# A change to a kernel

A Trainium2 kernel in raw Bass. Each change is traced through the code before it is run; then its result is given, and at the end why.

## The inputs

From the reference program:

~~~python
D_MODEL = 1024
BATCH = 1
SEQ = 256
DEPTH = 1
HEAD_DIM = 64
DIL_GROUPS = ((128, 1), (512, 4), (2048, 16))
N_DIL_GROUPS = 3
A_HEADS_PER_GROUP = 4
A_HEADS = N_DIL_GROUPS * A_HEADS_PER_GROUP
A_WIDTH = A_HEADS * HEAD_DIM
A_OUT = A_HEADS_PER_GROUP * HEAD_DIM
SB_HEADS = 8
SB_WIDTH = SB_HEADS * HEAD_DIM
BLOCK = 128
ROPE_THETA = 10000.0
MEM_LEN = 256
X_HEADS = 4
X_HEAD_DIM = 128
X_WIDTH = X_HEADS * X_HEAD_DIM
D_FF = ((8 * D_MODEL // 3 + 127) // 128) * 128
CONV_WIDTH = 3
EPS = 1e-6
IN_COLS = 3 * A_WIDTH + 3 * SB_WIDTH + 2 * D_MODEL
DEPTH_2 = 2
CHUNK = 64
D_POOL = D_MODEL // 4
POOL_WINDOWS = (2, 4, 8, 16)
N_POOL_GROUPS = len(POOL_WINDOWS)
POOL_GROUP = D_POOL // N_POOL_GROUPS
D_GMLP = 3 * D_MODEL // 8
GMLP_HEADS = 4
GMLP_HEAD_DIM = D_GMLP // GMLP_HEADS
GMLP_BLOCK = 128
D_CONV = D_MODEL - D_POOL - D_GMLP
CONV_WIDTH_2 = 31
D_MIX = D_POOL + D_GMLP + D_CONV
D_IN = D_POOL + 2 * D_GMLP + 2 * D_CONV
D_FF_2 = 2816
N_EXPERTS = 8
TOP_K = 2
def setup_inputs(seed=0):
    out = dict(first_inputs(seed))
    for name, value in second_inputs(seed + 1).items():
        if name != "x":
            out[name + "_2"] = value
    return out
def setup_inputs(seed=0):
    import zlib
    import numpy as np
    out = dict(_drawn_inputs(seed))
    spreads = {}
    factors = {'b_gate': 8.0,
     'ln_x_g': 4.219,
     'ln_mem_g': 7.967,
     'ln_ffn_g': 6.452,
     'conv_b': 8.0,
     'gm_norm_g_2': 3.542,
     'conv_ln_b_2': 3.648,
     'conv_pw_b_2': 2.989}
    for name, (base, spread) in spreads.items():
        noise = np.random.default_rng([zlib.crc32(name.encode()), seed]).standard_normal(out[name].shape)
        drawn = base * np.exp(spread * noise) if base else spread * noise
        out[name] = __import__('jax').numpy.asarray(drawn.astype(out[name].dtype))
    for name, factor in factors.items():
        out[name] = (out[name] * factor).astype(out[name].dtype)
    return out
~~~

## The kernel

This version passes the check below. Parts that the changes do not touch are left out, as marked.

~~~python
from collections import namedtuple
from contextlib import ExitStack
import numpy as np
import concourse.bass as bass
from concourse import mybir
F = mybir.dt.float32
FR = mybir.dt.float32r
I32 = mybir.dt.int32
ALU = mybir.AluOpType
ACT = mybir.ActivationFunctionType
AX = mybir.AxisListType.X
CAP = 128
SMALL = 64
# ... lines 14 to 28 left out
CCOL = {}
# ... lines 30 to 34 left out
def shape_constants(cap):
# ... lines 36 to 51 left out
        for b, (tb, sb) in enumerate(((0, 0), (1, 0), (1, 1))):
# ... lines 53 to 68 left out
    c["iota"] = np.tile(np.where(p < cap, p, -5000)[None, :], (128, 1))
# ... lines 70 to 72 left out
    c["eidx"] = np.tile(e[None, :] * 1.0, (128, 1))
    return np.concatenate([np.asarray(c[n], np.float32).reshape(128, k) for n, k in CONSTS], axis=1)
EVENTS = (
# ... lines 76 to 82 left out
    "sg sig mixp mix_sum mix_hi mix_lo xadd sq l_turn l_hi l_lo "
    "q xs xs_max xs_exp xs_p xt xt_ev xav "
# ... lines 85 to 91 stand in the diff
GROUPS = {"qk": 2, "va": 2, "va2": 2, "qkb": 2, "vb": 2, "xk": 2, "xv": 2, "ga": 2, "gb": 2, "bra": 8, "brb": 4,
          "wo": 4, "xq": 2, "xo": 4, "ug": 2, "uv": 2, "ud": 4, "mc": 2, "mv": 2, "mu": 2, "ma": 2, "mo0": 4,
# ... lines 94 to 97 left out
    def wait_ge(self, sem, value):
        if self.passed.get(sem.name, 0) < value:
            self.passed[sem.name] = value
            self.e.wait_ge(sem, value)
# ... lines 102 to 105 left out
        self.order, self.at = list(order), 0
    def take(self):
        b = self.order[self.at % len(self.order)]
        self.at += 1
        return b
# ... lines 111 to 121 left out
def program(nc, x, mem, consts, w, out, cap):
    ctx = ExitStack()
    with ctx:
        S = Events(*[ctx.enter_context(nc.semaphore(f"s_{n}")) for n in EVENTS])
        def at(name, shape, off, dt=F):
# ... lines 127 to 143 left out
        X = at("X", [128, 2, 1024], b0)
# ... lines 145 to 204 left out
        py = at("py", [128, 2, 256], ph + 59 * KB)
# ... lines 206 to 216 left out
        rr = at("rr", [128, 512], ph + 15 * KB)
        flag = at("flag", [128, 16], ph + 17 * KB, I32)
        lgT = at("lgT", [128, 256], ph + 12 * KB)
        Pm = at("Pm", [128, 2, 256], ph + 18 * KB, FR)
# ... lines 221 to 223 left out
        yH = at("yH", [128, 1024], ph + 30 * KB, FR)
        yL = at("yL", [128, 1024], ph + 34 * KB, FR)
        sg = [at(f"sg{i}", [128, 512], ph + 38 * KB + 4 * KB * i) for i in range(2)]
        hh = [at(f"hh{i}", [128, 512], ph + 40 * KB + 4 * KB * i) for i in range(2)]
        iota, before, tie, eidx = c2[:, 0:128], c2[:, 128:256], c2[:, 256:320], c2[:, 320:328]
        tie4 = tie.rearrange("p (e j) -> p e j", e=8)
# ... lines 230 to 232 left out
        gate = rr[:, 16:32].rearrange("p (t e) -> p t e", t=2)
        sel = rr[:, 32:48].rearrange("p (t e) -> p t e", t=2)
        pos = rr[:, 48:64].rearrange("p (t e) -> p t e", t=2)
        num, m1, z1 = rr[:, 64:72], rr[:, 72:74], rr[:, 74:76]
        A4 = rr[:, 128:256].rearrange("p (t e j) -> p t e j", t=2, e=8)
        B4 = rr[:, 256:384].rearrange("p (t e j) -> p t e j", t=2, e=8)
        rank, capv, ids = rr[:, 400:407], rr[:, 408:416], rr[:, 416:423]
        hot7 = rr[:, 424:473].rearrange("p (j e) -> p j e", j=7)
        posn = rr[:, 474:488].rearrange("p (t j) -> p t j", t=2)
        gaten = rr[:, 488:502].rearrange("p (t j) -> p t j", t=2)
# ... lines 243 to 248 left out
        PmS = at("PmS", [128, 2, 256], ph + 6 * KB, FR)
# ... lines 250 to 308 left out
            if l == 0:
                add_ffn(w["ffn_wg_2"][0], w["ffn_wu_2"][0], 0, w["ffn_wd_2"][0])
# ... lines 311 to 318 stand in the diff
                    j, i = chunks[c]
                    for name in ("moe_wg_2", "moe_wu_2"):
# ... lines 321 to 349 left out
        def prod(n, g=-1):
            return group_end[n][g]
# ... lines 352 to 382 left out
        def depth(n):
            return 3 if first_wide - 3 <= n < first_moe else 2
        pairs = [[0], [1, 2], [3, 4]]
        ends = [order.index((j, 6)) for j in range(8)]
# ... lines 387 to 400 stand in the diff
            return first_moe + idx + 6 * c + (4 if c < 55 else 0)
# ... lines 402 to 408 stand in the diff
            def slab(c, idx):
                if idx < 4:
                    return main_end + idx + (6 * c - 2 if c else 0)
# ... lines 412 to 424 stand in the diff
        its = [(j, tb) for j in range(4) for tb in range(2)]
        XS = 128.0 ** -0.5
# ... lines 427 to 440 left out
        def tensor(e):
# ... lines 442 to 444 left out
            def claim(b, *by):
                for sem, value in emptied[b]:
                    t.wait_ge(sem, value)
                emptied[b] = by
                return banks[b]
# ... lines 450 to 564 left out
            def attention_a():
                for i in range(len(its) + 2):
# ... lines 567 to 589 left out
                    if i >= 2:
# ... lines 591 to 595 left out
                        pairs = [(g, sb) for g in range(3) for sb in range(tb + 1)]
# ... lines 597 to 928 left out
            def routing():
# ... lines 930 to 940 left out
                mm.then_inc(S.logit, 1)
                b = bank["lg"] = ring.take()
                t.wait_ge(S.route_a, 2)
# ... lines 944 to 946 left out
                mm.then_inc(S.logit, 1)
                b = bank["rank"] = ring.take()
                t.wait_ge(S.route, 2)
                t.wait_ge(S.in_rt, 32)
                o = claim(b, (S.route, 3))
                e.matmul(o[:, 0:8], before, sel[:, 0, :], start=True, stop=True)
                e.matmul(o[:, 8:16], before, sel[:, 1, :], start=True, stop=False)
                e.matmul(o[:, 8:16], ones, sel[:, 0, :], start=False, stop=True).then_inc(S.logit, 1)
                bank["num"] = 0
                o = claim(0, (S.route, 6))
                e.matmul(o[:, 0:8], ones, sel[:, 0, :], start=True, stop=False)
                e.matmul(o[:, 0:8], ones, sel[:, 1, :], start=False, stop=True).then_inc(S.logit, 1)
            def mixture():
# ... lines 960 to 966 stand in the diff
                            o_ = 256 * jj + 128 * tb
# ... lines 968 to 974 stand in the diff
                        for q in range(3):
                            mm = e.transpose(o[:, 128 * q:128 * q + 128],
                                             PmS[:, tb, 64 * q:64 * q + 128].bitcast(F), ident)
                        mm.then_inc(S.pick_turn, 1)
# ... lines 979 to 1003 stand in the diff
                    o_ = 256 * max(j - 1, 0) % 512 + 128 * tb
                    return Pt[((j + 1) // 2) % 2][:, o_:o_ + 128]
                def scatter(j, tb, half):
                    b = bank["out", j, tb, half] = ring.take()
                    if j < 5:
                        t.wait_ge(S.ye_lo, 2 * j + 2)
                        t.wait_ge(S.pt, (j + 1) // 2 + 1)
                        o = claim(b, (S.moe_add, back_no[j, tb, half]))
                        e.matmul(o[:, :], placed(j, tb), yH[:, 512 * half:512 * half + 512], start=True, stop=False)
                        e.matmul(o[:, :], placed(j, tb), yL[:, 512 * half:512 * half + 512], start=False,
                                 stop=True).then_inc(S.scat, 1)
# ... lines 1015 to 1021 stand in the diff
                def turn_hidden(q):
                    j = order[q][0]
# ... lines 1024 to 1029 left out
                def rows_by(n, o, j, s):
                    if j < 5:
                        H, Lo = pieces(n)
                        t.wait_ge(S.lo, cut(n))
                        t.wait_ge(S.xg_hi, eviction((j + 1) // 2, 2 * s + 1, max(j - 1, 0) % 2))
                        t.wait_ge(S.xg_lo, eviction((j + 1) // 2, 2 * s + 1, max(j - 1, 0) % 2))
# ... lines 1036 to 1086 left out
                for c in range(len(order) + 1):
                    if c < len(order):
                        j, i = order[c]
                        for which in range(2):
                            b = bank["gu", c, which] = ring.take()
                            o = claim(b, (S.h if which else S.silu, c + 1))
                            for s in range(2):
# ... lines 1094 to 1103 stand in the diff
                            if i == 2:
                                turn_picks(p)
# ... lines 1106 to 1108 left out
                        if c == 7:
                            t.wait_ge(S.flag, 2)
                            flags["pe"] = e.value_load(flag[0:1, 0:1], min_val=0, max_val=1)
                    if c > 0:
                        for s in range(2):
                            down_by(slab_of(c - 1, 4 + s), c - 1, s)
                            for j, tb, half in back.get((c, s), ()):
# ... lines 1116 to 1133 stand in the diff
                    b = bank["pick again", p] = misc.take()
                    t.wait_ge(S.pick, B.picks(p))
                    o = claim(b, (S.pt, B.pair0 + p + 1))
                    for j in B.pairs[p]:
                        for tb in range(2):
                            o_ = 256 * (j % 2) + 128 * tb
                            mm = e.transpose(o[:, o_:o_ + 128],
                                             Pm[:, tb, 128 * (j % 2):128 * (j % 2) + 128].bitcast(F), ident)
                    mm.then_inc(S.pick_turn, 1)
                def collect(p, n, low):
                    b = bank["xg again", p, n, low] = misc.take()
                    src = tokL if low else tokH
                    width = 128 * len(B.pairs[p])
                    t.wait_ge(S.lrow if low else S.trh, 2 * (n // 2) + 2)
# ... lines 1148 to 1153 left out
                    mm.then_inc(S.gath_lo if low else S.gath_hi, 1)
                def placed(j, tb):
                    o_ = 256 * (j % 2) + 128 * tb
                    return Pt[(B.pair0 + j // 2) % 2][:, o_:o_ + 128]
                def scatter(j, tb, half):
                    b = bank["out again", j, tb, half] = misc.take()
                    t.wait_ge(S.ye_lo, B.y0 + 2 * j + 2)
                    t.wait_ge(S.pt, B.pair0 + j // 2 + 1)
                    o = claim(b, (S.moe_add, B.add0 + 4 * j + 2 * tb + half + 1))
                    e.matmul(o[:, :], placed(j, tb), yH[:, 512 * half:512 * half + 512], start=True, stop=False)
                    e.matmul(o[:, :], placed(j, tb), yL[:, 512 * half:512 * half + 512], start=False,
                             stop=True).then_inc(S.scat, 1)
# ... lines 1166 to 1177 left out
                for c in range(len(B.chunks) + 1):
# ... lines 1179 to 1203 left out
                    if c > 0:
                        q = c - 1
                        j, i = B.chunks[q]
                        for s in range(2):
                            n = B.slab(q, 4 + s)
                            H, Lo = pieces(n)
                            order = [(k, half) for k in range(2) for half in range(2)]
                            if (i, s) == (6, 1):
                                order = [(k, half) for half in range(2) for k in range(2)]
# ... lines 1213 to 1262 left out
        def scalar(e):
            a = Port(e)
            steps, done = [0], [1]
            def step(ins):
                steps[0] += 1
                ins.then_inc(S.act_step, 1)
                return steps[0]
# ... lines 1270 to 1288 left out
            def take(n):
                hi_to(n + depth(n))
# ... lines 1291 to 1518 left out
            def ffn(f):
# ... lines 1520 to 1555 left out
                for i in range(12):
                    G, V = fb[i % 2], fb[2 + i % 2]
                    if i == 3:
                        if f == 0:
                            a.wait_ge(S.xadd, 8)
                            row_load(grow[:, :], w["ln_f_g"], 1024, S.in_grow)
                            c0, width = CCOL["band"]
                            load(band[:, :, :].rearrange("p g t -> p (g t)"), consts[:, c0:c0 + width], S.in_band)
                            layer_loads(0)
                        else:
# ... lines 1566 to 1571 left out
                            c0 = CCOL["iota"][0]
# ... lines 1573 to 1693 left out
            def mixture():
# ... lines 1695 to 1713 left out
                def evict_few(n):
                    a.wait_ge(S.gath_s, n + 1)
                    copy(xgS[:, 2 * n:2 * n + 2, :], banks[bank["xg few", n]][:, :]
                         .rearrange("p (c s) -> p c s", c=2)[:, :, 0:192]).then_inc(S.xgs, 1)
# ... lines 1718 to 1729 left out
                for c in range(len(order) + 1):
                    held = []
                    if c < len(order):
                        j, i = order[c]
                        width = 512 if j < 5 else 256
# ... lines 1735 to 1740 left out
                        a.wait_ge(S.prod, prod(slab_of(c, 1)))
                        if c > 1:
# ... lines 1743 to 1752 stand in the diff
                            if i == 2:
                                turn_picks(p)
                            if 2 <= i <= 5:
                                held.append((p, i - 2))
                        if c == 7:
                            a.wait_ge(S.flag, 2)
                            flags["act"] = e.value_load(flag[0:1, 0:1], min_val=0, max_val=1)
                    if c > 0:
                        j, i = order[c - 1]
# ... lines 1762 to 1768 left out
                        if i == 6 and j < 5:
                            for half in range(2):
                                a.wait_ge(S.prod, prod(n, half))
                                if j > 0:
                                    a.wait_ge(S.scat, back_no[j - 1, 1, 1])
                                copy(yH[:, 512 * half:512 * half + 512], banks[half][:, :]).then_inc(S.ye_hi, 1)
# ... lines 1775 to 1878 left out
        def vector(e):
            v = Port(e)
            steps, roots, done = [0], [0], [1]
            def step(ins):
                steps[0] += 1
                ins.then_inc(S.step, 1)
                return steps[0]
# ... lines 1886 to 1901 left out
            def take(n):
                lo_to(n + depth(n))
# ... lines 1904 to 1908 left out
            def newton(slot, t):
# ... lines 1910 to 1914 left out
                for turn in range(3):
# ... lines 1916 to 1918 left out
                    for tb, (y, d, u) in enumerate(cols):
                        v.wait_ge(S.step, t[tb])
                        ins = e.scalar_tensor_tensor(y, u, 1.5, y, ALU.add, ALU.mult)
# ... lines 1922 to 1926 left out
            def mean_squares(slot, width, eps, sem, first, second):
                t = []
                for tb in range(2):
                    c0 = stat(3, slot, tb)
                    v.wait_ge(sem, first[tb])
                    t.append(step(e.tensor_scalar(c0, c0, -0.5 / width, -0.5 * eps, ALU.mult, ALU.add)))
                for tb in range(2):
                    c0, c1_, d = (stat(q, slot, tb) for q in (3, 4, 5))
# ... lines 1935 to 2191 left out
            def ffn(f):
# ... lines 2193 to 2204 left out
                def opening():
# ... lines 2206 to 2210 left out
                    def back(q):
# ... lines 2212 to 2294 left out
            def mixers(l):
# ... lines 2296 to 2299 left out
                def taps():
                    at = {}
                    order = [(k, 1) for k in range(3)]
                    order += [(k - 3 * (u == 2), u) for k in range(3, 34) for u in (1, 2)]
                    for k, u in order:
                        if k < 31:
                            o, src = co[:, u, :], hc[:, u, 2 + k:258 + k]
                            wk = prm[:, dwc + u + 3 * k:dwc + u + 3 * k + 1]
                            if k == 0:
                                v.wait_ge(S.th, 3 * l + u)
                                ins = e.tensor_scalar(o, src, wk, pcol("conv_dw_b_2", 3 * l + u), ALU.mult, ALU.add)
                            else:
                                v.wait_ge(S.taps, at[u])
                                ins = e.scalar_tensor_tensor(o, src, wk, o, ALU.mult, ALU.add)
# ... lines 2314 to 2411 left out
            def gm_squares(l):
                t = []
                for tb in range(2):
                    c0 = stat(3, 4, tb)
                    v.wait_ge(S.sq_gm, 4 * l + 2 * tb + 1)
                    t.append(step(e.tensor_scalar(c0, c0, -0.5 / 384, -0.5 * EPS, ALU.mult, ALU.add)))
                for tb in range(2):
                    c0, c1_, d = (stat(q, 4, tb) for q in (3, 4, 5))
# ... lines 2420 to 2427 left out
            def routing():
# ... lines 2429 to 2457 left out
                e.scalar_tensor_tensor(rr[:, 48:64], banks[bank["rank"]][:, 0:16], 1000.0, rr[:, 32:48], ALU.add,
                                       ALU.mult).then_inc(S.route, 1)
                v.wait_ge(S.route, 3)
                e.tensor_scalar(rr[:, 48:64], rr[:, 48:64], -1000.0, None, ALU.add).then_inc(S.route, 1)
            def token_low():
                for half, o in enumerate((slice(0, 512), slice(512, 1024))):
                    for tb in range(2):
                        v.wait_ge(S.trh, 2 * half + tb + 1)
                        e.scalar_tensor_tensor(tokL[:, tb, o], scr[:, tb, o], sm[:, tb:tb + 1],
                                               tokH[:, tb, o].bitcast(F), ALU.mult, ALU.subtract).then_inc(S.lrow, 1)
            def gates():
# ... lines 2469 to 2472 left out
                e.tensor_reduce(m1, L, AX, ALU.max, negate=True).then_inc(S.route, 1)
                v.wait_ge(S.route_a, 4)
                s = step(e.tensor_tensor(gate, gate, sel, ALU.mult))
                v.wait_ge(S.step, s)
                s = step(e.tensor_reduce(z1, gate, AX, ALU.add))
# ... lines 2478 to 2480 left out
                for tb in range(2):
                    e.tensor_scalar(gate[:, tb, :], gate[:, tb, :], z1[:, tb:tb + 1], None, ALU.mult)\
                        .then_inc(S.gate, 1)
# ... lines 2484 to 2543 stand in the diff
                    v.wait_ge(S.logit, 1)
                    for jj, j in enumerate(pairs[p]):
# ... lines 2546 to 2548 left out
                        e.tensor_copy(xgL[j % 3][:, 2 * n:2 * n + 2, :], src[:, :, 128 * jj:128 * jj + 128])\
                            .then_inc(S.xg_lo, 1)
                def add_block(j, tb, half):
                    xs = X[:, tb, 512 * half:512 * half + 512]
                    g = gaten[:, tb, j - 1:j] if j else gate[:, tb, 0:1]
                    e.scalar_tensor_tensor(xs, banks[bank["out", j, tb, half]][:, :], g, xs, ALU.mult,
                                           ALU.add).then_inc(S.moe_add, 1)
                def turned_hidden(q):
                    if order[q][0] < 5:
                        v.wait_ge(S.ht_hi, q + 1)
                        e.tensor_tensor(hTL[q % 2][:, :], banks[bank["h", q]][:, :], hTH[q % 2][:, :].bitcast(F),
                                        ALU.subtract).then_inc(S.ht_lo, 1)
                v.wait_ge(S.route, 4)
                v.wait_ge(S.in_rt, 32)
                pick(0)
# ... lines 2564 to 2567 left out
                for c in range(len(order) + 1):
                    held = []
                    if c < len(order):
                        j, i = order[c]
# ... lines 2572 to 2580 stand in the diff
                            lo_to(min(slab_of(c, s) + 2, main_end - 1))
                        v.wait_ge(S.silu, c + 1)
                        v.wait_ge(S.prod, prod(slab_of(c, 3)))
                        if c > 1:
                            v.wait_ge(S.h_turn, c - 1)
                        e.tensor_tensor(hh[c % 2][:, 0:width], sg[c % 2][:, 0:width],
                                        banks[bank["gu", c, 1]][:, 0:width], ALU.mult).then_inc(S.h, 1)
                        if j in (0, 2):
                            p = j // 2 + 1
                            if i == 1:
                                pick(p)
                            if 2 <= i <= 5:
                                held.append((p, i - 2))
                        if c == 7:
                            v.wait_ge(S.flag, 2)
                            flags["dve"] = e.value_load(flag[0:1, 0:1], min_val=0, max_val=1)
                    if c > 0:
                        j, i = order[c - 1]
                        n = slab_of(c - 1, 5)
                        for s in range(2):
# ... lines 2601 to 2603 left out
                            for j_, tb, half in back.get((c, s), ()):
                                v.wait_ge(S.scat, back_no[j_, tb, half])
                                add_block(j_, tb, half)
                            if s == 0 and c == len(order) - 1:
                                turned_hidden(c)
                        if i == 6 and j < 5:
                            for half in range(2):
                                o = slice(512 * half, 512 * half + 512)
                                v.wait_ge(S.ye_hi, 2 * j + half + 1)
# ... lines 2613 to 2620 stand in the diff
                        v.wait_ge(S.gath_lo, 4 * (B.pair0 + p))
                    for j in B.pairs[p]:
                        for tb in range(2):
                            e.tensor_scalar(Pm[:, tb, 128 * (j % 2):128 * (j % 2) + 128], iota, posj[:, j, tb:tb + 1], None,
                                            ALU.is_equal).then_inc(S.pick, 1)
                def evict(p, n):
                    v.wait_ge(S.gath_lo, 4 * (B.pair0 + p) + n + 1)
                    v.wait_ge(S.logit, 1)
                    for j in B.pairs[p]:
# ... lines 2630 to 2632 left out
                        e.tensor_copy(xgL[j % 3][:, 2 * n:2 * n + 2, :],
                                      src[:, :, 128 * (j % 2):128 * (j % 2) + 128]).then_inc(S.xg_lo, 1)
                def add_block(j, tb, half):
                    xs = X[:, tb, 512 * half:512 * half + 512]
                    v.wait_ge(S.gate, 2)
                    e.scalar_tensor_tensor(xs, banks[bank["out again", j, tb, half]][:, :], gatej[:, j, tb:tb + 1], xs, ALU.mult,
                                           ALU.add).then_inc(S.moe_add, 1)
                def turned_hidden(q):
                    v.wait_ge(S.ht_hi, B.c0 + q + 1)
                    e.tensor_tensor(hTL[q % 2][:, :], banks[bank["h again", q]][:, :], hTH[q % 2][:, :].bitcast(F),
                                    ALU.subtract).then_inc(S.ht_lo, 1)
# ... lines 2644 to 2646 left out
                for c in range(len(B.chunks) + 1):
# ... lines 2648 to 2668 left out
                    if c > 0:
# ... lines 2670 to 2681 left out
                        if i == 6:
                            for half in range(2):
                                o = slice(512 * half, 512 * half + 512)
                                v.wait_ge(S.ye_hi, B.y0 + 2 * j + half + 1)
                                split_cols(S.ye_lo, yL[:, o], yH[:, o], banks[half][:, :])
                j = B.jobs - 1
                for half in range(2):
                    for tb in range(2):
                        v.wait_ge(S.scat, B.scat0 + 4 * j + half + 1)
                        add_block(j, tb, half)
            def finish(k, added, Zo):
                v.wait_ge(S.in_grow, 48)
                for tb in range(2):
                    v.wait_ge(S.moe_add, added + tb + 1)
# ... lines 2696 to 2698 left out
                for tb in range(2):
                    v.wait_ge(S.root, roots[0] - 1 + tb)
                    v.wait_ge(S.moe_add, added + 2 + tb + 1)
                    e.scalar_tensor_tensor(Zo[:, tb, 512:1024], X[:, tb, 512:1024], stat(0, 6, tb), grow[:, 512:1024],
                                           ALU.mult, ALU.mult).then_inc(S.fin_v, 1)
            def overflow_jobs():
                ov, pre, hot, some = rr[:, 80:88], rr[:, 88:96], rr[:, 96:120], rr[:, 120:123]
# ... lines 2706 to 2712 stand in the diff
                s = step(e.tensor_tensor(tmp, ov.unsqueeze(1).broadcast_to([128, 8, 8]), tie4, ALU.mult))
                v.wait_ge(S.step, s)
                s = step(e.tensor_reduce(pre, tmp, AX, ALU.add))
                for j in range(3):
                    v.wait_ge(S.step, s)
                    s = step(e.scalar_tensor_tensor(hot3[:, j, :], pre, float(j), ov, ALU.is_equal, ALU.mult))
                    v.wait_ge(S.step, s)
                    step(e.tensor_reduce(some[:, j:j + 1], hot3[:, j, :], AX, ALU.add))
                    s = step(e.tensor_tensor(tmp[:, 0, :], hot3[:, j, :], eidx, ALU.mult))
# ... lines 2722 to 2724 left out
                    e.tensor_copy(flag[:, 8 + j:9 + j], rr[:, 77:78]).then_inc(S.flag, 1)
# ... lines 2726 to 2756 left out
            with e.If(flags["dve"] > 0):
                v = Port(e, v.passed)
                overflow_jobs()
                experts(Again)
# ... lines 2761 to 2766 stand in the diff
            e.memset(hc[:, :, 0:32], 0.0).then_inc(S.zero, 1)
            for l in range(2):
# ... lines 2769 to 2771 left out
                    e.tensor_scalar(diag[:, k, :], ident, prm[:, dwc + 3 * k:dwc + 3 * k + 1], None, ALU.mult)\
                        .then_inc(S.dwdiag, 1)
# ... lines 2774 to 2779 stand in the diff
                e.dma_start(dst, src).then_inc(sem, 16)
            def send(n):
                _, src, kc, cols = plan[n]
                dst = raws[home[n]][:, 0:kc * cols].rearrange("p (c n) -> p c n", n=cols)
                if earlier[n] in few_slabs:
                    s.wait_ge(S.prod, prod(earlier[n]))
                elif earlier[n] is not None:
# ... lines 2787 to 2798 left out
            for n in range(5):
                if n == 2:
                    c0 = CCOL["rot"][0]
# ... lines 2802 to 2807 left out
            c0 = CCOL["maskA"][0]
# ... lines 2809 to 2841 left out
        for name, k in PARAMS[2:]:
# ... lines 2843 to 2845 left out
            done = 0
# ... lines 2847 to 2886 left out
~~~

## The check

Each version is built for the chip and then run in the instruction-level simulator with its race detector on. The run must end, and the outputs must be finite and agree with the reference within bounds. A version can fail by a data race, a semaphore race, a deadlock, NaN or inf, wrong values, a read of memory that it has not written, or a refusal by the build. The simulator fills memory that was never written with NaN and refuses most reads of bytes that still belong to an earlier tile. The race detector takes semaphore waits and drains, with what follows from them, as order. Queue order serves between TensorE's matmuls and transposes, except in the row-tile case below; on another engine it does not order a compute instruction's write after an earlier compute instruction's read, whatever the distance. It also counts as data races, when nothing orders them, two engines on one PSUM bank and 32-partition quadrant, reads included; two matmuls from different row tiles of one tiling mode into one bank and quadrant; and two Pool instructions in which different Q7 cores both read or both write the same 16 partitions, the cores being counted from each operand's start partition. A wait on an engine's compute instruction covers its earlier compute instructions. Most reads of SBUF or PSUM bytes last written under another tensor's name are refused, padding included.

## Change 1, to the kernel above

~~~diff
--- before.py
+++ after.py
@@ -85,7 +85,7 @@
     "ur_v ur_a up_g cv_a cv cv_g yf h_hi h_lo us gx sq_g xres "
     "glu_s glu_a glu_t th taps mrow sq_gm vn ws_turn ws pool py gm yg dw co0 cat_mm cat_hi cat_lo "
     "cln_mm dd csq cln_v cln_diag "
-    "route_a rt_lo logit txg route trh pick lrow pick_turn pt gath_hi gath_lo xg_hi xg_lo "
+    "route_a rt_lo logit txg route trh pick pick_few order blank lrow pick_turn pt gath_hi gath_lo xg_hi xg_lo "
     "gate flag pts gath_s xgs ys silu h h_turn ht_hi ht_lo ye_hi ye_lo scat moe_add fin_sq fin_g fin_a fin_v"
 ).split()
 Events = namedtuple("Events", EVENTS)
@@ -311,8 +311,14 @@
         first_moe = len(plan)
         first_wide = 15
         assert (first_moe, (first_wide - first_moe) % 4) == (128, 3)
-        order = [(j, i) for j in (0, 1, 2, 3, 5, 6, 7, 4) for i in range(7)]
-        assert order[-1] == (4, 6) and len(order) == 56
+        order = [(0, 0), (0, 1)]
+        left = {False: [(j, i) for j in range(5) for i in range(7)][2:],
+                True: [(j, i) for j in range(5, 8) for i in range(7)]}
+        while left[False]:
+            few = (21 - len(left[True])) * 33 <= (33 - len(left[False])) * 19 and len(left[True]) > 2
+            order.append(left[few].pop(0))
+        order += left[True]
+        assert order[-2:] == [(7, 5), (7, 6)] and len(order) == 56
         def expert_slabs(chunks):
             for c in range(len(chunks) + 1):
                 if c < len(chunks):
@@ -387,14 +393,14 @@
         many = [sum(j < 5 for j, _ in order[:c]) for c in range(57)]
         back, back_no = {}, {}
         for j in sorted(range(8), key=lambda j: ends[j]):
-            if j != 4:
+            if j != 7:
                 for tb in range(2):
                     for half in range(2):
                         back.setdefault((ends[j] + 2 + tb, half if j < 5 else 0), []).append((j, tb, half))
         for key in sorted(back):
             for block in back[key]:
                 back_no[block] = len(back_no) + 1
-        assert max(back) <= (56, 1) and len(back_no) == 28
+        assert max(back) <= (56, 1) and len(back_no) == 28 and order[-1][0] == 7
         def slab_of(c, idx):
             if idx < 4:
                 return first_moe + idx + (6 * c - 2 if c else 0)
@@ -402,7 +408,7 @@
         def eviction(p, n, jj):
             return 4 * sum(len(q) for q in pairs[:p]) + n * len(pairs[p]) + jj + 1
         class Again:
-            jobs, c0, lo0, pair0, scat0, add0, y0 = 3, 56, 35, 3, 30, 32, 10
+            jobs, c0, lo0, pair0, scat0, add0, y0 = 3, 56, 35, 3, 32, 32, 10
             chunks = [(j, i) for j in range(3) for i in range(7)]
             pairs = [[0, 1], [2]]
             @staticmethod
@@ -412,13 +418,13 @@
                 return main_end + idx + 6 * c + (4 if c < 20 else 0)
             @staticmethod
             def picks(p):
-                return 18 + (4, 6)[p]
+                return 10 + (4, 6)[p]
             @staticmethod
             def taken_in(p, n, j):
                 return 20 + (2 * n + j + 1, 8 + n + 1)[p]
             @staticmethod
             def scattered(j):
-                return 30 + 4 * j + 4
+                return 32 + 4 * j + 4
         flags, bank = {}, {}
         later_params = []
         all8 = [(k, k) for k in range(8)]
@@ -960,7 +966,7 @@
                 ring = Ring(range(3, 8))
                 def turn_picks(p):
                     b = bank["pick", p] = ring.take()
-                    t.wait_ge(S.pick, (2, 14, 18)[p])
+                    t.wait_ge(S.pick, (2, 6, 10)[p])
                     o = claim(b, (S.pt, p + 1))
                     for jj in range(len(pairs[p])):
                         for tb in range(2):
@@ -968,7 +974,7 @@
                             mm = e.transpose(o[:, o_:o_ + 128], Pm[:, tb, 128 * jj:128 * jj + 128].bitcast(F), ident)
                     mm.then_inc(S.pick_turn, 1)
                 def turn_few_picks():
-                    t.wait_ge(S.pick, 10)
+                    t.wait_ge(S.pick_few, 8)
                     for tb in range(2):
                         b = bank["pick few", tb] = ring.take()
                         o = claim(b, (S.pts, tb + 1))
@@ -979,25 +985,26 @@
                 def collect(p, n, low):
                     b = bank["xg", p, n, low] = ring.take()
                     src = tokL if low else tokH
-                    width = 128 * len(pairs[p])
-                    t.wait_ge(S.pick, (2, 14, 18)[p])
+                    if p == 0:
+                        t.wait_ge(S.blank, 2)
+                    t.wait_ge(S.pick, (2, 6, 10)[p])
                     t.wait_ge(S.lrow if low else S.trh, 2 * (n // 2) + 2)
                     o = claim(b, (S.xg_lo if low else S.xg_hi, eviction(p, n, len(pairs[p]) - 1)))
                     for c in range(2):
                         for tb in range(2):
                             d = 128 * (2 * n + c)
-                            mm = e.matmul(o[:, 256 * c:256 * c + width], src[:, tb, d:d + 128], Pm[:, tb, 0:width],
+                            mm = e.matmul(o[:, 256 * c:256 * c + 256], src[:, tb, d:d + 128], Pm[:, tb, :],
                                           start=(tb == 0), stop=(tb == 1))
                     mm.then_inc(S.gath_lo if low else S.gath_hi, 1)
                 def collect_few(n):
                     b = bank["xg few", n] = ring.take()
-                    t.wait_ge(S.pick, 10)
+                    t.wait_ge(S.pick_few, 8)
                     o = claim(b, (S.xgs, n + 1))
                     for c in range(2):
                         d = 128 * (2 * n + c)
                         for q, src in enumerate((tokH, tokL)):
                             for tb in range(2):
-                                mm = e.matmul(o[:, 256 * c:256 * c + 192], src[:, tb, d:d + 128], PmS[:, tb, 0:192],
+                                mm = e.matmul(o[:, 256 * c:256 * c + 256], src[:, tb, d:d + 128], PmS[:, tb, :],
                                               start=(q, tb) == (0, 0), stop=(q, tb) == (1, 1))
                     mm.then_inc(S.gath_s, 1)
                 def placed(j, tb):
@@ -1015,7 +1022,7 @@
                     else:
                         t.wait_ge(S.ys, j - 4)
                         t.wait_ge(S.pts, 2)
-                        o = claim(b, (S.moe_add, back_no[j, tb, half]))
+                        o = claim(b, (S.moe_add, back_no[j, tb, half] if j < 7 else 28 + 2 * half + tb + 1))
                         q = 384 * tb + 128 * ((j - 5 + 2 * half) % 3)
                         e.matmul(o[:, :], PtS[64 * half:64 * half + 64, q:q + 128], ys[64 * half:64 * half + 64, :],
                                  start=True, stop=True).then_inc(S.scat, 1)
@@ -1094,10 +1101,10 @@
                                 rows_by(slab_of(c, 2 * which + s), o, j, s)
                             if which == 0 and c > 0:
                                 turn_hidden(c - 1)
-                        if c in (2, 3):
-                            collect_few(2 * c - 4)
-                            collect_few(2 * c - 3)
-                        if c == 6:
+                        if c < 2:
+                            collect_few(2 * c)
+                            collect_few(2 * c + 1)
+                        if c == 4:
                             turn_few_picks()
                         if j in (0, 2):
                             p = j // 2 + 1
@@ -1116,18 +1123,9 @@
                                 scatter(j, tb, half)
                             if s == 0 and c == len(order) - 1:
                                 turn_hidden(c)
-                for half in range(2):
-                    o = []
-                    for tb in range(2):
-                        b = bank["out", 4, tb, half] = ring.take()
-                        o.append(claim(b, (S.moe_add, 28 + 2 * half + tb + 1)))
-                    t.wait_ge(S.pt, 3)
-                    for y, done in ((yH, S.ye_hi), (yL, S.ye_lo)):
-                        t.wait_ge(done, 8 + half + 1)
-                        for tb in range(2):
-                            mm = e.matmul(o[tb][:, :], placed(4, tb), y[:, 512 * half:512 * half + 512],
-                                          start=y is yH, stop=y is yL)
-                    mm.then_inc(S.scat, 1)
+                for tb in range(2):
+                    for half in range(2):
+                        scatter(7, tb, half)
             def experts(B):
                 up, misc = Ring(range(4, 8)), Ring(range(2, 8))
                 def turn_picks(p):
@@ -1743,10 +1741,10 @@
                             a.wait_ge(S.h, c - 1)
                         e.activation(sg[c % 2][:, 0:width], banks[bank["gu", c, 0]][:, 0:width], ACT.Silu)\
                             .then_inc(S.silu, 1)
-                        if c in (2, 3):
-                            evict_few(2 * c - 4)
-                            evict_few(2 * c - 3)
-                        if c == 6:
+                        if c < 2:
+                            evict_few(2 * c)
+                            evict_few(2 * c + 1)
+                        if c == 4:
                             turn_few_picks()
                         if j in (0, 2):
                             p = j // 2 + 1
@@ -2484,60 +2482,16 @@
                 v.wait_ge(S.logit, 4)
                 e.tensor_copy(num, banks[bank["num"]][:, 0:8]).then_inc(S.route, 1)
                 v.wait_ge(S.route, 6)
-            def sort():
-                n7 = num[:, 1:8]
-                nj, ne = (n7.unsqueeze(d).broadcast_to([128, 7, 7]) for d in (1, 2))
-                A3 = rr[:, 128:177].rearrange("p (e j) -> p e j", e=7)
-                B3 = rr[:, 256:305].rearrange("p (e j) -> p e j", e=7)
-                C4 = rr[:, 128:226].rearrange("p (t j e) -> p t j e", t=2, j=7)
-                v.wait_ge(S.route, 6)
-                step(e.tensor_tensor(A3, nj, ne, ALU.is_gt))
-                s = step(e.tensor_tensor(B3, nj, ne, ALU.is_equal))
-                v.wait_ge(S.step, s)
-                s = step(e.tensor_tensor(B3, B3, tie4[:, 1:8, 1:8], ALU.mult))
-                v.wait_ge(S.step, s)
-                s = step(e.tensor_tensor(A3, A3, B3, ALU.add))
-                v.wait_ge(S.step, s)
-                s = step(e.tensor_reduce(rank, A3, AX, ALU.add))
-                v.wait_ge(S.step, s)
-                step(e.tensor_scalar(capv[:, 1:8], rank, 4.0, float(SMALL - cap), ALU.is_ge, ALU.mult))
-                s = step(e.tensor_tensor(hot7, rank.unsqueeze(1).broadcast_to([128, 7, 7]),
-                                         iota[:, 0:7].unsqueeze(2).broadcast_to([128, 7, 7]), ALU.is_equal))
-                v.wait_ge(S.step, s)
-                step(e.tensor_scalar(capv[:, 0:1], num[:, 0:1], 0.0, float(cap), ALU.mult, ALU.add))
-                step(e.tensor_scalar(capv[:, 1:8], capv[:, 1:8], float(cap), None, ALU.add))
-                s = step(e.tensor_tensor(A3, hot7, eidx[:, 1:8].unsqueeze(1).broadcast_to([128, 7, 7]), ALU.mult))
-                v.wait_ge(S.step, s)
-                s = step(e.tensor_reduce(ids, A3, AX, ALU.add))
-                v.wait_ge(S.step, s)
-                e.tensor_copy(flag[:, 1:8], ids).then_inc(S.flag, 1)
-                hot = hot7.unsqueeze(1).broadcast_to([128, 2, 7, 7])
-                for src, dst in ((pos, posn), (gate, gaten)):
-                    v.wait_ge(S.gate, 2)
-                    s = step(e.tensor_tensor(C4, hot, src[:, :, 1:8].unsqueeze(2).broadcast_to([128, 2, 7, 7]),
-                                             ALU.mult))
-                    v.wait_ge(S.step, s)
-                    s = step(e.tensor_reduce(dst, C4, AX, ALU.add))
-                    v.wait_ge(S.step, s)
-                s = step(e.tensor_tensor(rr[:, 80:88], num, capv, ALU.is_gt))
-                v.wait_ge(S.step, s)
-                s = step(e.tensor_reduce(rr[:, 76:77], rr[:, 80:88], AX, ALU.max))
-                v.wait_ge(S.step, s)
-                e.tensor_copy(flag[:, 0:1], rr[:, 76:77]).then_inc(S.flag, 1)
             def mixture():
                 def place(j, tb):
                     return posn[:, tb, j - 1:j] if j else pos[:, tb, 0:1]
                 def pick(p):
                     if p > 0:
                         v.wait_ge(S.gath_lo, 4 * p)
+                        v.wait_ge(S.flag, 2)
                     for jj, j in enumerate(pairs[p]):
                         for tb in range(2):
                             e.tensor_scalar(Pm[:, tb, 128 * jj:128 * jj + 128], iota, place(j, tb), None,
-                                            ALU.is_equal).then_inc(S.pick, 1)
-                def pick_few():
-                    for q, j in enumerate((5, 6, 7, 5)):
-                        for tb in range(2):
-                            e.tensor_scalar(PmS[:, tb, 64 * q:64 * q + 64], iota[:, 0:SMALL], place(j, tb), None,
                                             ALU.is_equal).then_inc(S.pick, 1)
                 def evict(p, n):
                     v.wait_ge(S.gath_lo, 4 * p + n + 1)
@@ -2572,9 +2526,6 @@
                         width = 512 if j < 5 else 256
                         for s in range(2):
                             lo_to(min(slab_of(c, s) + 2, main_end - 1))
-                        if c == 1:
-                            sort()
-                            pick_few()
                         if c > 0:
                             turned_hidden(c - 1)
                         for s in range(2, 4):
@@ -2613,8 +2564,8 @@
                                 split_cols(S.ye_lo, yL[:, o], yH[:, o], banks[half][:, :])
                 for half in range(2):
                     for tb in range(2):
-                        v.wait_ge(S.scat, 29 + half)
-                        add_block(4, tb, half)
+                        v.wait_ge(S.scat, 28 + 2 * tb + half + 1)
+                        add_block(7, tb, half)
             def experts(B):
                 def pick(p):
                     if p > 0:
@@ -2706,7 +2657,7 @@
                 hot3 = hot.rearrange("p (j e) -> p j e", j=3)
                 tmp = rr[:, 256:320].rearrange("p (a b) -> p a b", a=8)
                 tmp2 = rr[:, 320:336].rearrange("p (t e) -> p t e", t=2)
-                v.wait_ge(S.scat, 30)
+                v.wait_ge(S.scat, 32)
                 v.wait_ge(S.moe_add, 32)
                 v.wait_ge(S.fin_a, 2)
                 v.wait_ge(S.fin_v, 2)
@@ -2761,6 +2712,83 @@
                 finish(1, 40, Z2)
         def gpsimd(e):
             g = Port(e)
+            steps = [0]
+            def step(ins):
+                steps[0] += 1
+                ins.then_inc(S.order, 1)
+                return steps[0]
+            def sort():
+                n7 = num[:, 1:8]
+                def summed(dst, src, o):
+                    shape = src.shape[1:-1]
+                    n = int(np.prod(shape))
+                    t = rr[:, o:o + 3 * n].rearrange("p (e j) -> p e j", j=3)
+                    if len(shape) == 2:
+                        t = rr[:, o:o + 3 * n].rearrange("p (t e j) -> p t e j", e=7, j=3)
+                    col = [(slice(None),) * (len(shape) + 1) + (slice(k, k + 1),) for k in range(7)]
+                    low, high = ((slice(None),) * (len(shape) + 1) + (slice(k, k + 3),) for k in (0, 3))
+                    s = step(e.tensor_tensor(t, src[low], src[high], ALU.add))
+                    g.wait_ge(S.order, s)
+                    s = step(e.tensor_tensor(t[col[0]], t[col[0]], t[col[1]], ALU.add))
+                    step(e.tensor_tensor(t[col[2]], t[col[2]], src[col[6]], ALU.add))
+                    g.wait_ge(S.order, s + 1)
+                    return step(e.tensor_tensor(dst, t[col[0]], t[col[2]], ALU.add))
+                nj, ne = (n7.unsqueeze(d).broadcast_to([128, 7, 7]) for d in (1, 2))
+                A3 = rr[:, 128:177].rearrange("p (e j) -> p e j", e=7)
+                B3 = rr[:, 256:305].rearrange("p (e j) -> p e j", e=7)
+                C3 = rr[:, 320:369].rearrange("p (e j) -> p e j", e=7)
+                C4 = rr[:, 128:226].rearrange("p (t j e) -> p t j e", t=2, j=7)
+                g.wait_ge(S.route, 6)
+                s = step(e.tensor_tensor(C3, nj, ne, ALU.subtract))
+                g.wait_ge(S.order, s)
+                step(e.tensor_scalar(A3, C3, 0.0, None, ALU.is_gt))
+                s = step(e.tensor_scalar(B3, C3, 0.0, None, ALU.is_equal))
+                g.wait_ge(S.order, s)
+                s = step(e.tensor_tensor(B3, B3, tie4[:, 1:8, 1:8], ALU.mult))
+                g.wait_ge(S.order, s)
+                s = step(e.tensor_tensor(A3, A3, B3, ALU.add))
+                g.wait_ge(S.order, s)
+                s = summed(rank.unsqueeze(2), A3, 184)
+                g.wait_ge(S.order, s)
+                step(e.tensor_scalar(capv[:, 1:8], rank, 4.0, float(SMALL - cap), ALU.is_ge, ALU.mult))
+                s = step(e.tensor_tensor(C3, rank.unsqueeze(1).broadcast_to([128, 7, 7]),
+                                         iota[:, 0:7].unsqueeze(2).broadcast_to([128, 7, 7]), ALU.subtract))
+                g.wait_ge(S.order, s)
+                s = step(e.tensor_scalar(hot7, C3, 0.0, None, ALU.is_equal))
+                g.wait_ge(S.order, s)
+                step(e.tensor_scalar(capv[:, 0:1], num[:, 0:1], 0.0, float(cap), ALU.mult, ALU.add))
+                step(e.tensor_scalar(capv[:, 1:8], capv[:, 1:8], float(cap), None, ALU.add))
+                s = step(e.tensor_tensor(A3, hot7, eidx[:, 1:8].unsqueeze(1).broadcast_to([128, 7, 7]), ALU.mult))
+                g.wait_ge(S.order, s)
+                s = summed(ids.unsqueeze(2), A3, 184)
+                g.wait_ge(S.order, s)
+                e.tensor_copy(flag[:, 1:8], ids).then_inc(S.flag, 1)
+                hot = hot7.unsqueeze(1).broadcast_to([128, 2, 7, 7])
+                for src, dst in ((pos, posn), (gate, gaten)):
+                    g.wait_ge(S.gate, 2)
+                    s = step(e.tensor_tensor(C4, hot, src[:, :, 1:8].unsqueeze(2).broadcast_to([128, 2, 7, 7]),
+                                             ALU.mult))
+                    g.wait_ge(S.order, s)
+                    s = summed(dst.unsqueeze(3), C4, 232)
+                    g.wait_ge(S.order, s)
+                s = step(e.tensor_tensor(rr[:, 80:88], num, capv, ALU.subtract))
+                g.wait_ge(S.order, s)
+                s = step(e.tensor_scalar(rr[:, 80:88], rr[:, 80:88], 0.0, None, ALU.is_gt))
+                g.wait_ge(S.order, s)
+                s = summed(rr[:, 76:77].unsqueeze(1), rr[:, 80:87].unsqueeze(1), 184)
+                g.wait_ge(S.order, s)
+                s = step(e.tensor_tensor(rr[:, 76:77], rr[:, 76:77], rr[:, 87:88], ALU.add))
+                g.wait_ge(S.order, s)
+                s = step(e.tensor_scalar(rr[:, 76:77], rr[:, 76:77], 0.0, None, ALU.is_gt))
+                g.wait_ge(S.order, s)
+                e.tensor_copy(flag[:, 0:1], rr[:, 76:77]).then_inc(S.flag, 1)
+            def place(j, tb):
+                return posn[:, tb, j - 1:j] if j else pos[:, tb, 0:1]
+            def pick_few():
+                for q, j in enumerate((5, 6, 7, 5)):
+                    for tb in range(2):
+                        e.tensor_scalar(PmS[:, tb, 64 * q:64 * q + 64], iota[:, 0:SMALL], place(j, tb), None,
+                                        ALU.is_equal).then_inc(S.pick_few, 1)
             e.memset(stage[:, :, :], 0.0).then_inc(S.zero, 1)
             e.memset(sm[:, 250:252], 0.0).then_inc(S.zero, 1)
             g.wait_ge(S.xadd, 8)
@@ -2774,6 +2802,12 @@
                 g.wait_ge(S.ws_turn, l + 1)
                 g.wait_ge(S.dwdiag, 32 * l + 31)
                 e.memset(wsT[64:128, :, 0:64], 0.0).then_inc(S.dwdiag, 1)
+            g.wait_ge(S.prod, prod(first_moe - 1))
+            for tb in range(2):
+                e.tensor_scalar(Pm[:, tb, 128:256], iota, -1.0, None, ALU.is_equal).then_inc(S.blank, 1)
+            sort()
+            g.wait_ge(S.lrow, 4)
+            pick_few()
         def sync(e):
             s = Port(e)
             def load(dst, src, sem):
~~~

### Trace

1. The hunks in order.
- EVENTS: adds `pick_few`, `order`, `blank`.
- `order`: many-token and few-token chunks interleaved, ending on (7,5),(7,6).
- `back`: expert 7 instead of 4 is left for the tail.
- `Again`: `scat0` 32, `picks` base 10, `scattered` base 32.
- TensorE: `S.pick` waits become (2,6,10); few picks wait `S.pick_few` 8; `collect` and `collect_few` read all 256 columns of `Pm` and `PmS`; `collect` for p=0 waits `S.blank` 2; the claim for j=7 changes; `collect_few` moves to c<2, `turn_few_picks` to c=4; the tail is four `scatter(7, ...)`.
- ScalarE: `evict_few` at c<2, `turn_few_picks` at c=4.
- VectorE: `sort` and `pick_few` removed; `pick` waits `S.flag` 2; the tail adds expert 7; overflow waits `S.scat` 32.
- GpSimd: new `sort`, `summed`, `pick_few`, and a fill of `Pm[:, tb, 128:256]`.

2. The new `order`. With f few and m many chunks taken, few is chosen when 33f <= 19m. (f,m)=(0,0) few; (1,0) many; (1,1) many; (1,2): 33<=38 few; (2,2),(2,3) many; (2,4): 66<=76 few. So c=0..8 are (0,0),(0,1),(5,0),(0,2),(0,3),(5,1),(0,4),(0,5),(5,2). Few stops at f=19, and (7,5),(7,6) follow the last many chunk (4,6) at c=53. The first assert holds, length 2+33+21=56.

3. Does `back` fit? `ends[4]`=53 gives keys (55,·),(56,·), the largest (56,1). Seven experts times four blocks give 28. The second assert holds.

4. Semaphore counts. `S.pick` on VectorE: 2 for p=0, 4 for p=1, 4 for p=2, so 2, 6, 10, and `Again.picks` continues at 14, 16. `S.scat`: 28 plus four tail increments is 32. The tail issues (tb,half)=(0,0),(0,1),(1,0),(1,1) as 29..32, which matches `28 + 2 * tb + half + 1`. VectorE adds half-outer, giving `moe_add` 29=(0,0), 30=(1,0), 31=(0,1), 32=(1,1), matching `28 + 2 * half + tb + 1`. The counts agree.

5. Is there a wait cycle at the start? TensorE at c=0 waits `pick_few` 8. GpSimd needs `S.route` 6, `S.gate` 2 and `S.lrow` 4, raised by `gates` and `token_low`, which the old `sort` and `collect` also required before c=1. The call sites are left out. `pick(1)` waits `S.flag` 2, which GpSimd raises without needing any expert chunk. No cycle appears in the printed lines.

6. The tail scatters use row tiles 0 and 64 (`PtS[64 * half:64 * half + 64]`). Each takes its own bank from `ring.take()` over five banks, so consecutive row tiles land in different banks, and reuse passes through `claim`.

7. `PmS` coverage. `pick_few` writes q=0..3, columns 0..256 for both tb, so the widened read `PmS[:, tb, :]` is fully written after `pick_few` 8. Output `o[:, 256*c:256*c+256]` fills 512 columns of one bank. `Pm[:, tb, 128:256]` is written by GpSimd before `blank` 2; `iota` holds p or -5000, never -1, so zeros land there. VectorE rewrites those columns in `pick(1)` after `gath_lo` 4, which follows TensorE's wait on `blank`. That chain orders it.

8. Operand legality on GpSimd. No new operand is in PSUM: `num` was copied to `rr` by VectorE. All operands start at partition 0 over 128 partitions, so each Q7 core keeps its own 16. `Pm` and `PmS` are float32r outputs from GpSimd; whether the build accepts this, the Trainium skill does not say.

9. The `sort` head, steps numbered on `S.order`. 1: C3 (`rr[:, 320:369]`), waited. 2: A3, 3: B3, waited at 3. 4, 5 waited. `summed(rank, A3, 184)` uses t at 184:205, clear of A3 at 128:177. 6 waited; 7 writes t col 0 and reads col 1, 8 writes col 2, disjoint; wait `s + 1`=8; 9 writes `rank`, waited. 10 writes `capv[:, 1:8]`, 11 rewrites C3, waited at 11. 12 writes `hot7`, waited. 13, 14, 15 touch `capv[0]`, `capv[1:8]` and A3, disjoint; wait 15 covers them. `ids` by 16..19. Each read follows a wait.

10. The next neighbours on GpSimd: `e.tensor_copy(flag[:, 1:8], ids).then_inc(S.flag, 1)` reads `rr[:, 416:423]`; nothing later rewrites `ids`. C4 at 128:226 overlaps A3 and t(184), whose last reader, step 19, was waited. `summed(dst, C4, 232)` has shape (2,7), n=14, t at 232:274, overlapping B3 (256:305), last read at step 5, waited. `src[low]` on the last axis e sums e=0..6, the same as the former reduce.

11. The flag. `rr[:, 80:88]` = num − capv, then `> 0`, equal to the old `is_gt`. `summed` over shape (1,) adds columns 80..86, column 87 is added, then `> 0`, equal to the old max. `dst` is `rr[:, 76:77].unsqueeze(1)`, [128,1,1], and `t[col[0]]` is [128,1,1]. Does another engine use column 76? Lines 2478 to 2480 are left out; the old `sort` wrote it after `S.gate` 2, and so does the new one.

12. Cross-engine use of the scratch. A4/B4 (128:384) belong to routing, finished before `route` 3, and GpSimd waits `route` 6. `gates` is still possibly running between `route` 6 and `gate` 2? In `gates` the `S.gate` increments precede the `num` copy that makes `route` 6, and a wait on a compute instruction covers the engine's earlier compute instructions. `iota`, `tie4`, `eidx` arrive under `S.in_rt` 32. `sort` is covered through `route` 6, since TensorE waited `in_rt` 32 before `logit` 3 and 4.

13. The fill of `Pm` runs before `sort`: `g.wait_ge(S.prod, prod(first_moe - 1))`, then reads `iota`. Is the load of `c2` ordered before it? The load is issued by ScalarE in `ffn(1)` at `i == 3` (line 1572 region) and completes on `S.in_rt`. The printed waits on `in_rt` are TensorE's in `routing` before the rank matmuls and VectorE's `v.wait_ge(S.in_rt, 32)` before `pick(0)`. Both come after slab 127, the last slab before the experts, since routing follows that layer's output projection. So `prod(127)` fires before any printed wait on `in_rt`. GpSimd's earlier waits (`xadd`, `ws_turn`, `dwdiag`) are earlier still. The DMA write of `iota` and this GpSimd read have no ordering chain in the printed lines, whatever the timing.

14. The same fill writes `Pm` at `ph + 18 KB`, a region shared by phase tensors. `prod(127)` orders TensorE's earlier reads only; which earlier tensors overlap those bytes is left out, so that second exposure stays open.

15. `S.flag` now has both first increments from GpSimd in order, and the overflow increments from VectorE follow its wait at 2. `gaten` and `posn` reads on VectorE follow `flag` 2 from c=1. No semaphore race there.

16. Weighing. Counts, asserts and the `sort` chain close. The unordered access is the GpSimd read of `iota` in the `Pm` fill against its load, met before any expert work, and flagged on every schedule unless an unprinted `in_rt` wait precedes slab 127. A build refusal of a GpSimd operand form would come earlier but is not shown by any line. The forecast is a data race.

Verdict before the run: it fails with a data race (chance of passing: 33 in 100).

### Result

The version failed with a data race.

~~~text
RaceCondition: Single-core race (core 0)
READ(X_66) without proper synchronization with prior op WRITE(X_66) which is DVE instruction #1432, but this READ is only synchronized with DVE instructions through #1431.
Prior Instruction I-18096 : DVE TensorScalarPtr wait:S[s_scat]>=27 out=[dt.float32@X_66_set+1024:[[2048, 128], [1, 512]]] in=[dt.float32@bank5_set:[[512, 128], [1, 512]], dt.float32@rr_142_set+498:[[512, 128], [1, 1]], dt.float32@X_66_set+1024:[[2048, 128], [1, 512]]] op0=AluOpType.mult reverse0=False op1=AluOpType.add reverse1=False apply_transpose=False is_tensor_scalar_addr=False is_scalar_tensor_tensor=True is_tensor_tensor_scan=False negate_second_output=False  update:S[s_moe_add]++1
Current Instruction I-18102 : DVE TensorScalarPtr wait:S[s_scat]>=31 out=[dt.float32@X_66_set+1024:[[2048, 128], [1, 512]]] in=[dt.float32@bank4_set:[[512, 128], [1, 512]], dt.float32@rr_142_set+501:[[512, 128], [1, 1]], dt.float32@X_66_set+1024:[[2048, 128], [1, 512]]] op0=AluOpType.mult reverse0=False op1=AluOpType.add reverse1=False apply_transpose=False is_tensor_scalar_addr=False is_scalar_tensor_tensor=True is_tensor_tensor_scan=False negate_second_output=False  update:S[s_moe_add]++1
~~~

## Trying a fix

Both instructions are VectorE adds into `X[:, 1, 0:512]`. The prior one waits `scat` 27 and reads `rr+498`, which is `gaten` for expert 4, tb 1; the current one waits 31 and reads `rr+501`, expert 7, tb 1. In the new `order`, `ends[4]` is 53, so expert 4's blocks get keys (55,0) to (56,1) and `back_no` 25 to 28. The tail adds expert 7 to the same blocks at once. Previously expert 7 ended at chunk 48, with keys 50 and 51, so later chunks lay between. `scat` 31 proves only what TensorE had waited for, short of `moe_add` 27, and VectorE's queue does not order the read after the write. The changed tail, now `add_block(7, tb, half)`, must wait for `moe_add` 28, which counts all four predecessors. In `back`, adds to one block by successive experts lie at least three chunks apart.

~~~diff
--- before.py
+++ after.py
@@ -2565,4 +2565,5 @@
                 for half in range(2):
                     for tb in range(2):
+                        v.wait_ge(S.moe_add, 28)
                         v.wait_ge(S.scat, 28 + 2 * tb + half + 1)
                         add_block(7, tb, half)
~~~

All 28 adds of `back` precede the tail in VectorE's own program, so the wait for 28 cannot deadlock; it covers blocks 25 to 28, and `Port` emits it once. It adds no increment, so the counts up to 32 stand. The detector reached the tail without reporting the `Pm` fill of steps 13 and 14. What remains is a later fault in `finish` or the overflow path, whose printed counts agree. A pass is likely. Chance of passing: 86 in 100.

The patched version passed the check.

The run confirms that the wait for `moe_add` 28 closes the race in the check; the patched version was not run on a chip. It is a cure and gives up no part of the change. The try's "at least three chunks apart" is false: `ends[5]` is 19 and `ends[1]` is 20, so their adds into one block are one chunk apart. Those adds were not reported.

## Why change 1 failed

The rule comes from the message: the read must be synchronized with the earlier write, and VectorE's queue does not supply that. Before the change, the tail's `yL` matmuls waited on `S.ye_lo`, which VectorE raised at c=56 after every loop add. `scatter(7, ...)` waits on `S.ys`, `S.pts` and its bank's claim instead.

Likely only the checker objects. The Trainium skill's "VectorE: DVE Perf Modes" measured stale reads between consecutive ops, removed by one intervening op; here adds (4,1,1) and (7,0,0) intervene.

The trace in hindsight. The outcome was reached by a wrong cause. Step 13 decided it, blaming GpSimd's `iota` read in the `Pm` fill. Its "no ordering chain in the printed lines, whatever the timing" rested on left-out lines. Step 16's "The unordered access is the GpSimd read of `iota`" is false: the patched version keeps the fill unchanged and passes, and the reported pair is two VectorE adds on `X`.

Step 3 placed expert 4 at keys (55,·) and (56,·), and step 4 counted 29 to 32 correctly. Neither checked `X` between those adds or listed the removed `S.ye_lo` wait.

The pass settles, for the check only, the doubts of steps 5, 8, 11 and 14, which rested on left-out lines or on what the build accepts. Step 14's "orders TensorE's earlier reads only" is too narrow: the check takes what follows from a wait as order, so the wait on `prod(127)` also covers what TensorE had itself waited for.

To carry over. When a reordering replaces a tail block, list the waits removed with it, then check each in-place accumulation into the same columns on one engine for a semaphore chain from the previous add. Matching counts and bank claims do not by themselves supply that chain.
